# A change to a kernel

A Trainium2 kernel in raw Bass. Each change is traced through the code before it is run; then its result is given, and at the end why.

## The inputs

From the reference program:

~~~python
D_MODEL = 1024
BATCH = 1
SEQ = 1024
DEPTH = 1
GRID_W = 64
MIX_WIDTH = D_MODEL
NA_HEADS = 8
NA_HEAD_DIM = 64
NA_WIDTH = NA_HEADS * NA_HEAD_DIM
NA_WIN_R = 8
NA_WIN_C = 16
NA_QCB = 16
NA_KCB = 32
NA_NCB = GRID_W // NA_QCB
HG_HEADS = 4
HG_DK = 128
HG_DV = 128
HG_FDIM = HG_HEADS * HG_DK
HG_WIDTH = HG_HEADS * HG_DV
HG_CHUNK = 64
D_FF = 4 * D_MODEL
RMS_EPS = 1e-6
SPLIT_SIZES = (NA_WIDTH, NA_WIDTH, NA_WIDTH, HG_FDIM, HG_FDIM, HG_FDIM, HG_WIDTH, HG_WIDTH)
D_IN_PROJ = 3 * NA_WIDTH + 3 * HG_FDIM + 2 * HG_WIDTH
kernel_name = "hybrid_natten_hgrn2_encoder_block"
_drawn_inputs = setup_inputs
def setup_inputs(seed: int = 0) -> dict:
    key = jax.random.key(seed)
    ks = jax.random.split(key, 14)
    f32 = jnp.float32
    nrm = lambda k, shape, s: jax.random.normal(k, shape, f32) * s
    return {
        "x": jax.random.normal(ks[0], (BATCH, SEQ, D_MODEL), f32),
        "w_in": nrm(ks[1], (DEPTH, D_MODEL, D_IN_PROJ), D_MODEL ** -0.5),
        "w_out": nrm(ks[2], (DEPTH, MIX_WIDTH, D_MODEL), MIX_WIDTH ** -0.5),
        "attn_norm_w": 1.0 + nrm(ks[3], (DEPTH, D_MODEL), 0.02),
        "mlp_norm_w": 1.0 + nrm(ks[4], (DEPTH, D_MODEL), 0.02),
        "q_norm_w": 1.0 + nrm(ks[5], (DEPTH, NA_HEAD_DIM), 0.02),
        "k_norm_w": 1.0 + nrm(ks[6], (DEPTH, NA_HEAD_DIM), 0.02),
        "rpb": nrm(ks[7], (DEPTH, NA_HEADS, 2 * NA_WIN_R - 1, 2 * NA_WIN_C - 1), 0.02),
        "hg_norm_w": 1.0 + nrm(ks[8], (DEPTH, HG_DV), 0.02),
        "lb_fwd": 1.0 + nrm(ks[9], (DEPTH + 1, HG_FDIM), 0.1),
        "lb_bwd": 1.0 + nrm(ks[10], (DEPTH + 1, HG_FDIM), 0.1),
        "w_up": nrm(ks[11], (DEPTH, D_MODEL, D_FF), D_MODEL ** -0.5),
        "w_down": nrm(ks[12], (DEPTH, D_FF, D_MODEL), D_FF ** -0.5),
    }
def setup_inputs(seed=0):
    import zlib
    import numpy as np
    out = dict(_drawn_inputs(seed))
    spreads = {}
    factors = {'attn_norm_w': 3.204,
     'mlp_norm_w': 10.432,
     'q_norm_w': 8.0,
     'k_norm_w': 8.0,
     'rpb': 64.0,
     'hg_norm_w': 6.439}
    for name, (base, spread) in spreads.items():
        noise = np.random.default_rng([zlib.crc32(name.encode()), seed]).standard_normal(out[name].shape)
        drawn = base * np.exp(spread * noise) if base else spread * noise
        out[name] = __import__('jax').numpy.asarray(drawn.astype(out[name].dtype))
    for name, factor in factors.items():
        out[name] = (out[name] * factor).astype(out[name].dtype)
    return out
~~~

## The kernel

This version passes the check below. Parts that the changes do not touch are left out, as marked.

~~~python
from contextlib import ExitStack
import numpy as np
import concourse.bass as bass
from concourse import mybir
F32 = mybir.dt.float32
F32R = mybir.dt.float32r
U8 = mybir.dt.uint8
I32 = mybir.dt.int32
ALU = mybir.AluOpType
ACT = mybir.ActivationFunctionType
P = 128
D = 1024
S = 1024
KT = D // P
TT = S // P
HALF = 512
NA_HEADS, NA_DIM = 8, 64
PAIRS = NA_HEADS // 2
GRID = 64
NG, NB = 4, 4
BAND = 32
BAND_START = [0, 8, 24, 32]
# ... lines 23 to 37 left out
CHUNK = 128
NCH = S // CHUNK
HALVES = [1, 2, 4, 8, 16, 32, 64]
# ... lines 41 to 44 left out
GATE_MIN = -41.0
RING, STAGE = 4, 2
FBLK = 2
OUT_BLOCKS = KT // FBLK
UPS = 4 * D // (2 * P)
UP_ORDER = (1, 7, 5, 6, 2, 4, 3)
UP_SEQ = [(0, 1), (0, 2), (1, 1), (1, 2), (0, 7), (1, 7), (0, 5), (1, 5), (0, 6), (0, 4), (0, 3), (1, 6), (1, 4), (1, 3)]
UP_SEQ += [(j, p) for j in range(2, UPS) for p in UP_ORDER]
UP_AT = {jp: n for n, jp in enumerate(UP_SEQ)}
SUMMED = (7, 5, 6, 3)
# ... lines 55 to 61 stand in the diff
DOWN_SUMMED = (5, 6, 7, 4)
SLOTS = 14 * DOWNS
W_SLOTS = 4
# ... lines 65 to 67 left out
def shape_tables():
# ... lines 69 to 80 left out
    for k, n in enumerate([0, 1, 3]):
        first = np.clip(16 * n + c - 8, 0, GRID - 16) - BAND_START[n]
# ... lines 83 to 103 left out
TILES = weight_tiles()
N_IN = 32
N_TILES = len(TILES)
# ... lines 107 to 115 left out
UNITS = proj_units()
# ... lines 117 to 134 left out
    return sum((UNITS[i][0] in BY_ACT) == by_act for i in range(n + 1))
def hybrid_block(nc, x, w_in, w_out, attn_norm_w, mlp_norm_w, q_norm_w, k_norm_w, rpb, hg_norm_w,
                 lb_fwd, lb_bwd, w_up, w_down, tables, masks, out):
    ctx = ExitStack()
    with ctx:
# ... lines 140 to 142 left out
        def place(name, shape, dt, size=4):
            t = nc.alloc_sbuf_tensor_at(name, shape, dt, offset=at[0])
            at[0] += int(np.prod(shape[1:])) * size + 31 & ~31
            return t
        uT_hi = place("uT_hi", [P, KT, S], F32R)
        uT_lo = place("uT_lo", [P, KT, S], F32R)
        w_hi = place("w_hi", [P, RING, 1024], F32R)
        w_lo = place("w_lo", [P, RING, 1024], F32R)
        stage = place("stage", [P, STAGE, 1024], F32)
# ... lines 152 to 166 left out
        one_col = place("one_col", [P, 1], F32)
        work = at[0]
# ... lines 169 to 202 left out
        BWD, FWD = 0, 1
# ... lines 204 to 217 left out
        def chunk_queries(n, c):
            blocks = CHUNK // (2 * HALVES[n])
            return query_halves(n)[:, :, blocks * c:blocks * c + blocks, :].rearrange("p d b x -> p b d x")
        def group_queries(n, cg):
            blocks = S // (4 * HALVES[n])
            return query_halves(n)[:, :, blocks * cg:blocks * cg + blocks, :]
        def query_factor(n, cg):
            s, m = HALVES[n], S // HALVES[n]
            v = products(n)[:, 1:1 + 2 * (m - 1)].rearrange("p (d r) -> p d r", d=2)[:, :, 0:m - 1:2]
            blocks = m // 4
# ... lines 228 to 240 left out
        def changing_factor(n):
            s, m = HALVES[n], S // HALVES[n]
            if n == NHALF - 1:
                return products(n)[:, 0:m:2].unsqueeze(2).unsqueeze(3).to_broadcast([P, m // 2, 1, s])
            v = products(n)[:, 0:2 * (m + 3)].rearrange("p (d r) -> p d r", d=2)[:, :, 0:m:4]
            return v.rearrange("p d b -> p b d").unsqueeze(3).to_broadcast([P, m // 4, 2, s])
        def chunk_decay(d, c):
            return decay[NHALF][:, NCH * d + c:NCH * d + c + 1]
        at[0] = work
# ... lines 250 to 256 stand in the diff
        first = int(nc.sbuf_base) + 31 & ~31
        set_of = {p: over(f"set{p}", [P, 2, 4, HALF], F32R, place_)
# ... lines 259 to 280 stand in the diff
            f, at_ = {1: (0, 0), 7: (0, 0), 6: (0, 0), 3: (0, 0), 2: (0, HALF), 5: (1, 0), 4: (1, HALF)}[p]
            return up_raw(j, f)[:, at_:at_ + HALF]
        def down_raw(sub, l, j):
            t = (stage, raw_b)[l][:, :, :] if sub % 3 == 0 else (raw_1, raw_2)[sub % 3 - 1][:, 2 * l:2 * l + 2, :]
            return t[:, :, HALF * j:HALF * j + HALF]
        def down_operand(m):
            big, s, q = m // 14, m % 14 // 2, m % 2
# ... lines 288 to 294 stand in the diff
        A11, S1, S2, S4, S3, A12, A22, A21 = range(8)
        na_back = nc.alloc_sbuf_tensor_at("na_back", [P, PAIRS, S], F32, offset=work + TT * 512 * 4)
        assert max(end_attention + 8192, end_hgrn, end_mlp) <= int(nc.sbuf_usable_end), (
            end_attention, end_hgrn, end_mlp, int(nc.sbuf_usable_end))
        bank = [ctx.enter_context(nc.psum_tensor(f"bank{i}", [P, HALF], F32)) for i in range(8)]
        v_dram = [nc.dram_tensor(f"v_dram{i}", [S, 512], F32).ap() for i in range(2)]
        na_dram = nc.dram_tensor("na_dram", [PAIRS * P, S], F32).ap()
# ... lines 302 to 307 left out
        w_load = [sem(f"w_load{i}") for i in range(STAGE)]
        w_split = sem("w_split")
        w_used = sem("w_used")
# ... lines 311 to 317 left out
        proj_done = sem("proj_done")
# ... lines 319 to 361 left out
        m_lo = sem("m_lo")
        down_done = sem("down_done")
        added = sem("added")
        row_load = sem("row_load")
        h_store = sem("h_store")
        y_turned = sem("y_turned")
# ... lines 368 to 375 left out
        x_lo = sem("x_lo")
        up_done = sem("up_done")
        up_used = sem("up_used")
        p1_kept = sem("p1_kept")
        u2_done = sem("u2_done")
        u3_done = sem("u3_done")
        c11_taken = sem("c11_taken")
        c22_taken = sem("c22_taken")
# ... lines 384 to 395 left out
        b_hi = sem("b_hi")
# ... lines 397 to 402 left out
        resid_load = [sem(f"resid_load{t}") for t in range(TT)]
# ... lines 404 to 407 left out
        cleared = sem("cleared")
        def count(r, per_turn, n):
# ... lines 410 to 416 stand in the diff
                return up_used, 7 * UPS - 6 + 2 * m
            return down_used, m - 3
# ... lines 419 to 443 left out
        def out_bank(i, bank0):
            return bank[bank0 + (i + 2) % 4]
        def uT_bank(n):
            return bank[4 + n % 4]
        def mixer_tile(k):
            return na_back[:, k, :] if k < PAIRS else h_v[:, :, P * (k - PAIRS):P * (k - PAIRS) + P]
# ... lines 450 to 459 left out
        def _(sp):
# ... lines 461 to 497 left out
            for n, (kind, where) in enumerate(TILES):
# ... lines 499 to 526 left out
                if n >= STAGE:
                    sp.wait_ge(w_split, 2 * (n - STAGE + 1))
                dst = stage[:, n % STAGE, :]
                if kind == "in":
                    sp.dma_start(dst.rearrange("p (k c) -> p k c", k=KT),
                                 w_in_v[:, :, where:where + P]).then_inc(w_load[n % STAGE], 16)
                else:
                    sp.dma_start(dst, w_out_v[where]).then_inc(w_load[n % STAGE], 16)
            def load_up(j):
                for f in range(2):
# ... lines 537 to 543 stand in the diff
                    sp.dma_start(up_raw(j, f).rearrange("p (k c) -> p k c", k=KT),
                                 w_up_v[:, :, col:col + P]).then_inc(x_raw[2 * (j % 2) + f], 16)
            def store_acts(j, i):
                if i in (A11, A12, A22):
                    sp.wait_ge(squared[i], j + 1)
# ... lines 549 to 563 stand in the diff
                    t = (stage, raw_b)[l][:, :, :] if sub % 3 == 0 else (raw_1, raw_2)[sub % 3 - 1][:, 2 * l:2 * l + 2, :]
                    sp.dma_start(t, w_down_v[sub, l]).then_inc(v_raw[sub % 3][l], 16)
            def load_acts(m):
# ... lines 567 to 598 stand in the diff
            load_acc(1)
            load_down(2)
            for m in range(4, SLOTS):
                if m == 6:
                    for i in (S1, S3, S2, S4):
                        store_acts(UPS - 1, i)
# ... lines 605 to 621 left out
        def _(pool):
            def split(i, loaded, used, turn):
# ... lines 624 to 626 left out
                pool.tensor_tensor(w_hi[:, i, :], stage[:, i % STAGE, :],
                                   one_col[:, 0:1].to_broadcast([P, 1024]), ALU.mult).then_inc(w_split, 1)
                pool.wait_ge(w_split, turn + 1)
                pool.tensor_tensor(w_lo[:, i, :], stage[:, i % STAGE, :], w_hi[:, i, :].bitcast(F32),
                                   ALU.subtract).then_inc(w_split, 1)
            pool.wait_ge(ready_cols, 2)
            for i in range(RING):
                split(i, 16 * (i // STAGE + 1), None, 2 * i)
            def split_turns(first, end):
                with pool.Fori(first, end, 1) as r:
# ... lines 637 to 644 stand in the diff
                    pool.wait_ge(x_raw[2 * (j % 2) + 1], 16 * (j // 2 + 1))
                    pool.wait_ge(x_lo, UP_AT[(j, 1)] + 1)
                    pool.tensor_tensor(here, here, up_operand(j, 5), ALU.subtract).then_inc(x_sum, 1)
                elif p == 5:
                    pool.wait_ge(x_sum, SUMS[(j, 7)])
                    pool.tensor_tensor(here, here, up_operand(j, 4), ALU.add).then_inc(x_sum, 1)
                elif p == 6:
                    pool.wait_ge(x_lo, UP_AT[(j, 7)] + 1)
                    pool.tensor_tensor(here, up_operand(j, 4), here, ALU.subtract).then_inc(x_sum, 1)
# ... lines 654 to 661 stand in the diff
                low, high = u_tok[:, t, 0:HALF], u_tok[:, 4 + t, 0:HALF]
                pool.tensor_tensor(low, high, low, ALU.subtract).then_inc(t13_sum, 1)
# ... lines 664 to 677 stand in the diff
            own = [0]
            def step(ins):
                ins.then_inc(act_own, 1)
                own[0] += 1
                act.wait_ge(act_own, own[0])
            def rms(norm, t):
                if norm == 0:
                    src, scratch = x_tok, vs[:, :, :, :].rearrange("p a b c -> p (a b c)")
                else:
                    src, scratch = resid, u_tok[:, t, :]
                step(act.activation(scratch, src[:, t, :], ACT.Square, accum_out=ssq[:, norm, t:t + 1]))
                step(act.activation(rstd[:, norm, t:t + 1], ssq[:, norm, t:t + 1], ACT.Ln,
                                    scale=1.0 / D, bias=eps_col[:, 0:1]))
                act.activation(rstd[:, norm, t:t + 1], rstd[:, norm, t:t + 1], ACT.Exp,
                               scale=-0.5).then_inc(sq_done, 1)
            def take_uT(norm, n):
                k, half = n % KT, n // KT
# ... lines 695 to 833 left out
            def mixer_hi(b):
                if b == 0:
# ... lines 836 to 846 stand in the diff
                        act.activation(dst, mixer_tile(FBLK * b + f), ACT.Copy).then_inc(m_hi, 1)
            def take_set(g):
                act.wait_ge(y_turned, g + 1)
                if SETS[g // 4] == 5:
                    act.wait_ge(h_store, 16 * TT)
                if SETS[g // 4] == 4:
                    act.wait_ge(t4_sum, 4)
                act.activation(set_part(SETS[g // 4], 0, g % 4), bank[SET_BANK[g]][:, :], ACT.Copy).then_inc(y_hi, 1)
            def up_weights(n):
                j, p = UP_SEQ[n]
                if p in SUMMED:
                    act.wait_ge(x_sum, SUMS[(j, p)])
                else:
                    act.wait_ge(x_raw[2 * (j % 2) + (p == 4)], 16 * (j // 2 + 1))
                act.wait_ge(*up_freed(n))
                act.activation(ring_part(w_hi, n), up_operand(j, p), ACT.Copy).then_inc(x_hi, 1)
# ... lines 863 to 869 stand in the diff
                act.wait_ge(up_done, UP_AT[(j, 2)] + 1)
                if j:
                    act.wait_ge(a_store[A11], 16 * j)
                    act.wait_ge(a_sum, 4 * j - 2)
                act.activation(abuf[:, A11, :], bank[4 * (j % 2)][:, :], ACT.Relu).then_inc(c11_taken, 1)
                act.wait_ge(c11_taken, j + 1)
                act.activation(abuf[:, A11, :], abuf[:, A11, :], ACT.Square).then_inc(squared[A11], 1)
            def square(j, i):
                act.wait_ge({A22: c22_taken, A12: c21_taken, A21: c12_taken}[i], j + 1)
# ... lines 879 to 882 left out
            def down_weights(m):
                big, s, q = m // 14, m % 14 // 2, m % 2
                sub = 2 * big + q
                if DOWN_ORDER[s] in DOWN_SUMMED:
                    act.wait_ge(v_sum, sums_of(m))
                else:
                    act.wait_ge(v_raw[sub % 3][int(DOWN_ORDER[s] != 1)], 16 * (sub // 3 + 1))
                act.wait_ge(*slot_freed(m))
                act.activation(down_slot(w_hi, m), down_operand(m), ACT.Copy).then_inc(v_hi_done, 1)
            def down_acts(m):
                act.wait_ge(b_raw[m % 4], 16 * (m // 4 + 1))
                if m < 4:
# ... lines 895 to 901 stand in the diff
                if t == 4:
                    act.wait_ge(norm_load, 16)
                    for n in range(KT):
                        take_uT(0, n)
                act.wait_ge(x_load[t], 16)
                rms(0, t)
            for dst, a, b in ((na_mask[:, :, :, :].rearrange("p s r c -> p (s r c)"), M_NA, M_END),
                              (hg_mask[:, :, :].rearrange("p l i -> p (l i)"), M_HG, M_NA)):
                act.dma_start(dst.bitcast(I32), masks[:, a // 4:b // 4]).then_inc(mask_load, 16)
# ... lines 911 to 974 left out
            for n in last:
                unit(n)
# ... lines 977 to 1009 stand in the diff
            up_weights(16)
            square(0, A12)
            up_weights(17)
            square(0, A21)
            up_weights(18)
            take_c11(1)
            square(1, A22)
            up_weights(19)
            square(1, A12)
            up_weights(20)
            for j in range(2, UPS):
                square(j - 1, A21)
                keep_p1(j)
# ... lines 1023 to 1038 stand in the diff
            for m in range(2, SLOTS):
                down_weights(m)
                down_acts(m)
        @block.vector
        def _(dve):
            own = [0]
            def step(ins):
                ins.then_inc(dve_own, 1)
                own[0] += 1
                dve.wait_ge(dve_own, own[0])
            def normalise_tokens(norm, t):
                dve.wait_ge(sq_done, TT * norm + t + 1)
                if norm == 0:
                    dve.tensor_scalar(x_tok[:, t, :], x_tok[:, t, :], rstd[:, 0, t:t + 1], None, ALU.mult).then_inc(u_ready, 1)
                else:
                    dve.wait_ge(row_load, 16)
                    dve.scalar_tensor_tensor(u_tok[:, t, :], resid[:, t, :], rstd[:, 1, t:t + 1], w_row[:, :],
                                             ALU.mult, ALU.mult).then_inc(u_ready, 1)
            def take_set(g):
                dve.wait_ge(y_hi, g + 1)
                if SETS[g // 4] == 3:
                    dve.wait_ge(h_store, 16 * TT)
                p, k = SETS[g // 4], g % 4
                dve.tensor_tensor(set_part(p, 1, k), bank[SET_BANK[g]][:, :], set_part(p, 0, k).bitcast(F32),
                                  ALU.subtract).then_inc(y_lo, 1)
            def take_uT(norm, n):
                k, half = n % KT, n // KT
# ... lines 1066 to 1074 left out
            def clamp_gate(n):
                kind = UNITS[n][0]
                if kind in ("ff", "fb", "hg"):
# ... lines 1078 to 1081 left out
                    ins = dve.tensor_scalar(gate_t[:, :], bank[n % 2][:, :], GATE_MIN, None, ALU.max)
# ... lines 1083 to 1209 left out
            def chain_states(h):
# ... lines 1211 to 1213 left out
                for d in range(2):
                    for j in range(2):
                        chunks = (((0, 1, 2, 3), (4, 5, 6)), ((7, 6, 5, 4), (3, 2, 1)))[d][j]
                        dve.wait_ge(upd_done, 4 * h + 2 * d + j + 1)
                        for k, c in enumerate(chunks):
                            src = bank[4 + 2 * d + j][:, P * k:P * k + P]
                            dst = state[:, d, c - d, :]
                            if c == (0, 7)[d]:
                                ins = dve.tensor_copy(dst, src)
                            else:
                                last = state[:, d, c - 1 if d == 0 else c, :]
                                ins = dve.scalar_tensor_tensor(dst, last, chunk_decay(1 - d, c), src, ALU.mult, ALU.add)
# ... lines 1226 to 1229 left out
            def head_result(h):
                for part in range(2):
                    n = 2 * h + part
                    dve.wait_ge(o_rs, n + 1)
                    y = mixer_tile(PAIRS + h)[:, 4 * part:4 * part + 4, :]
                    dve.scalar_tensor_tensor(y, bank[6 + part][:, :].rearrange("p (c i) -> p c i", i=P), gnorm[:, 0:1],
                                             tmp[:, part, :].rearrange("p (c i) -> p c i", i=P),
                                             ALU.mult, ALU.mult).then_inc(o_norm, 1)
            def mixer_lo(b):
# ... lines 1239 to 1245 stand in the diff
            dve.memset(eps_col[:, :], EPS).then_inc(ready_cols, 1)
            dve.memset(one_col[:, :], 1.0).then_inc(ready_cols, 1)
            for t in range(TT):
                if t == 4:
                    dve.wait_ge(norm_load, 16)
                    for n in range(KT):
# ... lines 1252 to 1322 left out
            mixer_lo(0)
# ... lines 1324 to 1326 left out
            for part in range(2):
                gated_part(HG_HEADS - 1, part)
            def add_bank(i, bank0):
# ... lines 1330 to 1362 stand in the diff
                dve.wait_ge(up_done, UP_AT[(j, 6)] + 1)
# ... lines 1364 to 1374 stand in the diff
                if j:
                    dve.wait_ge(a_store[A12], 16 * j)
                dve.tensor_tensor(abuf[:, A12, :], u2[:, j % 2, :], b[2][:, :], ALU.add).then_inc(c21_taken, 1)
                dve.wait_ge(up_done, UP_AT[(j, 3)] + 1)
                dve.tensor_tensor(abuf[:, A21, :], u2[:, j % 2, :], b[3][:, :], ALU.add).then_inc(c12_taken, 1)
            def act_sums(j):
                a = [abuf[:, i, :] for i in range(8)]
# ... lines 1382 to 1392 left out
            def down_weights(m):
                big, s, q = m // 14, m % 14 // 2, m % 2
                sub = 2 * big + q
                here = down_operand(m)
                b12, b21, b22 = down_raw(sub, 0, 1), down_raw(sub, 1, 0), down_raw(sub, 1, 1)
                if DOWN_ORDER[s] == 5:
                    dve.wait_ge(v_lo_done, m - 1)
                    dve.tensor_tensor(here, b12, here, ALU.subtract).then_inc(v_sum, 1)
                elif DOWN_ORDER[s] == 6:
                    dve.wait_ge(v_raw[sub % 3][1], 16 * (sub // 3 + 1))
                    dve.wait_ge(v_lo_done, m - 1)
                    dve.tensor_tensor(here, b22, here, ALU.subtract).then_inc(v_sum, 1)
                elif DOWN_ORDER[s] == 7:
                    dve.wait_ge(v_sum, sums_of(m) - 4)
                    dve.tensor_tensor(here, b22, here, ALU.subtract).then_inc(v_sum, 1)
                elif DOWN_ORDER[s] == 4:
                    dve.wait_ge(v_lo_done, m - 1)
                    dve.tensor_tensor(here, b21, here, ALU.subtract).then_inc(v_sum, 1)
                dve.wait_ge(v_hi_done, m + 1)
                dve.tensor_tensor(down_slot(w_lo, m), here, down_slot(w_hi, m).bitcast(F32),
                                   ALU.subtract).then_inc(v_lo_done, 1)
            up_results(0)
# ... lines 1415 to 1423 stand in the diff
            for m in range(0, SLOTS, 2):
                for n in (m + 2, m + 3):
                    if n < SLOTS:
                        down_weights(n)
# ... lines 1428 to 1438 left out
        def _(pe):
# ... lines 1440 to 1443 left out
            ring = (w_hi, w_lo)
            uT = (uT_hi, uT_lo)
            def transpose_tokens(n):
                k, half = n % KT, n // KT
# ... lines 1448 to 1451 left out
                for t in range(4):
                    ins = pe.transpose(b[:, P * t:P * t + P], x_tok[:, 4 * half + t, P * k:P * k + P], ident)
                ins.then_inc(uT_done, 1)
            def turn_set(g):
                p, k = SETS[g // 4], g % 4
                t0, col = {1: (0, 0), 2: (0, HALF), 7: (4, 0), 5: (0, 0), 3: (4, HALF), 6: (0, 0), 4: (0, HALF)}[p]
                if p in (1, 2):
                    pe.wait_ge(u_ready, TT + 4)
                elif p == 3:
                    pe.wait_ge(u_ready, TT + 8)
                elif p == 6:
                    pe.wait_ge(t2_sum, 4)
                elif p == 4:
                    pe.wait_ge(t4_sum, 4)
                else:
                    pe.wait_ge(t13_sum, 8)
                before = [i for i in range(g) if SET_BANK[i] == SET_BANK[g]]
                if before:
                    pe.wait_ge(y_lo, before[-1] + 1)
# ... lines 1471 to 1477 stand in the diff
                ins.then_inc(y_turned, 1)
            def projection(n, ks=range(KT)):
                kind, what, part = UNITS[n]
# ... lines 1481 to 1487 left out
                if kind in ("v", "hv"):
# ... lines 1489 to 1492 left out
                    for k in ks:
                        a = [t[:, k, P * part:P * part + P] for t in uT]
                        w = [t[:, r:r + 2, P * k:P * k + P] for t in ring]
                        dst = b[:, 0:256]
                        first = pe.matmul(dst, a[0], w[0], start=k == 0, stop=False)
# ... lines 1498 to 1500 left out
                        ins = pe.matmul(dst, a[1], w[0], start=False, stop=k == KT - 1)
                else:
# ... lines 1503 to 1506 left out
                    for k in ks:
                        w = [t[:, r, P * k:P * k + P] for t in ring]
                        u = [t[:, k, part * HALF:part * HALF + HALF] for t in uT]
                        first = pe.matmul(b[:, :], w[0], u[0], start=k == 0, stop=False)
# ... lines 1511 to 1513 left out
                        ins = pe.matmul(b[:, :], w[1], u[0], start=False, stop=k == KT - 1)
# ... lines 1515 to 1668 left out
            for h in range(HG_HEADS):
                for i in range(PIECES):
# ... lines 1671 to 1676 left out
                    elif i == 8:
                        chunk_products(h, lambda q: take_steps(steps[len(steps) * q // 4:len(steps) * (q + 1) // 4]))
# ... lines 1679 to 1711 stand in the diff
                if j < 2:
                    pe.wait_ge(y_lo, 4 * SETS.index(p) + 4)
                if p == 2:
                    pe.wait_ge(p1_kept, j + 1)
                elif p == 4:
                    pe.wait_ge(u3_done, j + 1)
                elif p == 3:
                    pe.wait_ge(c22_taken, j + 1)
# ... lines 1720 to 1739 stand in the diff
                big, s, q = m // 14, m % 14 // 2, m % 2
                chain = DOWN_ORDER[s] in (5, 3, 2)
                pe.wait_ge(v_lo_done, m + 1)
                pe.wait_ge(b_lo, m + 1)
                for t in range(4):
# ... lines 1745 to 1751 left out
                    dst = bank[4 * chain + t][:, :]
                    for k in range(2):
# ... lines 1754 to 1756 left out
                        first = pe.matmul(dst, a[0], w[0], start=start, stop=False, skip_group_check=True)
# ... lines 1758 to 1760 left out
                        ins = pe.matmul(dst, a[1], w[0], start=False, stop=q == 1 and k == 1, skip_group_check=True)
# ... lines 1762 to 1785 left out
~~~

## The check

Each version is built for the chip and then run in the instruction-level simulator with its race detector on. The run must end, and the outputs must be finite and agree with the reference within bounds. A version can fail by a data race, a semaphore race, a deadlock, NaN or inf, wrong values, a read of memory that it has not written, or a refusal by the build. The simulator fills memory that was never written with NaN and refuses most reads of bytes that still belong to an earlier tile. The race detector takes semaphore waits and drains, with what follows from them, as order. Queue order serves between TensorE's matmuls and transposes, except in the row-tile case below; on another engine it does not order a compute instruction's write after an earlier compute instruction's read, whatever the distance. It also counts as data races, when nothing orders them, two engines on one PSUM bank and 32-partition quadrant, reads included; two matmuls from different row tiles of one tiling mode into one bank and quadrant; and two Pool instructions in which different Q7 cores both read or both write the same 16 partitions, the cores being counted from each operand's start partition. A wait on an engine's compute instruction covers its earlier compute instructions. Most reads of SBUF or PSUM bytes last written under another tensor's name are refused, padding included.

## Change 1, to the kernel above

~~~diff
--- before.py
+++ after.py
@@ -55,7 +55,9 @@
 SUMS = {jp: sum(p in SUMMED for _, p in UP_SEQ[:n + 1]) for n, jp in enumerate(UP_SEQ)}
 SETS = (1, 2, 7, 5, 3, 6, 4)
 SET_BANK = (4, 5, 6, 7, 4, 5, 6, 7, 1, 5, 3, 7, 1, 5, 0, 1, 5, 0, 1, 5, 0, 1, 5, 0, 5, 0, 5, 0)
-SET_IN = {(1, 1): 2, (1, 2): 3, (1, 7): 4, (0, 5): 5, (1, 5): 6}
+TURNED_AT = {(1, 1, 2): 8, (1, 1, 3): 9, (1, 2, 0): 10, (1, 2, 1): 11, (1, 2, 2): 12, (1, 2, 3): 13, (0, 7, 0): 14,
+             (0, 7, 1): 15, (0, 7, 2): 16, (0, 7, 3): 17, (1, 7, 0): 18, (1, 7, 1): 19, (0, 5, 2): 20, (0, 5, 3): 21,
+             (1, 5, 0): 22, (1, 5, 1): 23, (0, 6, 0): 24, (0, 6, 1): 25, (0, 6, 2): 26, (0, 6, 3): 27}
 UP_BANK = {1: 0, 2: 0, 6: 1, 7: 2, 4: 2, 5: 3, 3: 3}
 DOWNS = 4
 DOWN_ORDER = (1, 5, 6, 3, 7, 2, 4)
@@ -250,7 +252,7 @@
         u_tok = place("u_tok", [P, TT, D], F32)
         acts = place("acts", [P, 2, 2, FBLK, S], F32R)
         resid = place("resid", [P, TT, D], F32)
-        u3 = place("u3", [P, HALF], F32)
+        w_row = place("w_row", [P, D], F32)
         end_mlp = at[0]
         def over(name, shape, dt, offset):
             return nc.alloc_sbuf_tensor_at(name, shape, dt, offset=offset)
@@ -259,22 +261,24 @@
                   for p, place_ in ((1, first), (6, first + 16384), (7, first + 32768), (2, first + 49152),
                                     (5, work + 81920), (3, work + 65536))}
         set_4 = over("set4", [P, 8, D], F32R, work)
-        w_row = over("w_row", [P, D], F32, first + 16384)
         raw_b = over("raw_b", [P, 2, D], F32, work + 32768)
         s1 = over("s1", [P, 2, HALF], F32, work + 40960)
         u2 = over("u2", [P, 2, HALF], F32, work + 45056)
+        mixed = [acts[:, 0], over("mixed1", [P, 2, FBLK, S], F32R, first + 49152),
+                 over("mixed2", [P, 2, FBLK, S], F32R, first + 16384), acts[:, 1]]
+        w_late = over("w_late", [P, FBLK, 2, D], F32R, first + 32768)
         abuf = over("abuf", [P, 8, HALF], F32, work + 49152)
         a_split = over("a_split", [P, 4, 2, D], F32R, first)
-        a_raw = over("a_raw", [P, 4, D], F32, work + 81920)
+        a_raw = over("a_raw", [P, 4, 2, D], F32, work)[:, :, :, HALF:D]
         raw_1 = over("raw_1", [P, 4, D], F32, first + 32768)
-        raw_2 = over("raw_2", [P, 4, D], F32, work)
+        raw_2 = over("raw_2", [P, 4, D], F32, work + 81920)
         acc = (over("acc_a", [P, 4, D], F32, first + 49152), over("acc_b", [P, 4, D], F32, work + 65536))
         def set_part(p, lo, k):
             if p == 4:
                 return set_4[:, 4 * lo + k, 0:HALF]
             return set_of[p][:, lo, k, :]
         def ring_part(t, n):
-            return t[:, n % 8 // 2, HALF * (n % 2):HALF * (n % 2) + HALF]
+            return t[:, (n + 4) % 8 // 2, HALF * (n % 2):HALF * (n % 2) + HALF]
         def up_raw(j, f):
             return (stage if j % 2 == 0 else raw_b)[:, f, :]
         def up_operand(j, p):
@@ -288,7 +292,9 @@
             l, j = {1: (0, 0), 5: (0, 0), 6: (0, 0), 4: (0, 0), 3: (1, 1), 7: (0, 1), 2: (1, 0)}[DOWN_ORDER[s]]
             return down_raw(2 * big + q, l, j)
         def down_slot(t, m):
-            return t[:, m % 4, :].rearrange("p (k c) -> p k c", k=2)
+            return t[:, (m + 2) % 4, :].rearrange("p (k c) -> p k c", k=2)
+        def split_of(m, lo):
+            return a_split[:, m % 4, lo, :].rearrange("p (k c) -> p k c", k=2)
         def acc_part(p, t):
             i, half = {0: (0, 0), 1: (1, 1), 2: (0, 1), 3: (0, 1), 4: (1, 1), 5: (0, 0), 6: (1, 0)}[p]
             return acc[i][:, t, HALF * half:HALF * half + HALF]
@@ -410,7 +416,7 @@
             return n if r is None else r * per_turn + n
         def up_freed(n):
             if n < 8:
-                return w_used, N_TILES - 2 if n < 4 else N_TILES
+                return w_used, N_TILES - 4 if n < 4 else N_TILES
             return up_used, n - 7
         def slot_freed(m):
             if m < 4:
@@ -537,7 +543,7 @@
                     if j == 0:
                         sp.wait_ge(w_split, 2 * (N_TILES - 1 + f))
                     elif j == 1:
-                        sp.wait_ge(down_done, 16 * (OUT_BLOCKS - 1))
+                        sp.wait_ge(down_done, 16)
                     else:
                         sp.wait_ge(x_lo, UP_AT[(j - 2, (3, 4)[f])] + 1)
                     col = (2 * j + f) * P
@@ -549,15 +555,15 @@
                 else:
                     sp.wait_ge(a_sum, 4 * j + {S1: 1, S3: 2, S2: 3, S4: 4}[i])
                 sp.dma_start(a_v[j, i], abuf[:, i, :]).then_inc(a_store[i], 16)
-            def load_down(sub):
-                for l in range(2):
+            def load_down(sub, halves=(0, 1)):
+                for l in halves:
                     if sub == 0:
                         j = UPS - 2 + l
                         sp.wait_ge(x_lo, max(UP_AT[(j, 3)], UP_AT[(j, 4)]) + 1)
                     elif sub == 1:
                         sp.wait_ge(up_used, UP_AT[(UPS - 1, 7)] + 1)
                     elif sub == 2:
-                        sp.wait_ge(up_used, UP_AT[(UPS - 1, 4)] + 1)
+                        sp.wait_ge(up_used, UP_AT[(UPS - 1, 5)] + 1)
                     else:
                         big, q = divmod(sub - 3, 2)
                         sp.wait_ge(v_lo_done, 14 * big + 12 + q + 1)
@@ -567,32 +573,36 @@
                 big, s, q = m // 14, m % 14 // 2, m % 2
                 j = 4 * big + 2 * q
                 if m < 4:
-                    sp.wait_ge(up_used, UP_AT[(UPS - 1, 5)] + 1)
+                    sp.wait_ge(y_turned, 28)
                 else:
                     sp.wait_ge(b_lo, m - 3)
                 sp.wait_ge(a_store[s], 16 * (j + 2))
-                sp.dma_start(a_raw[:, m % 4, :].rearrange("p (k c) -> p k c", k=2),
+                sp.dma_start(a_raw[:, m % 4, :, :],
                              a_v[j:j + 2, s].rearrange("k p c -> p k c")).then_inc(b_raw[m % 4], 16)
             def load_acc(i):
                 sp.wait_ge(up_used, UP_AT[(UPS - 1, (2, 3)[i])] + 1)
                 sp.wait_ge(h_store, 16 * TT)
                 sp.dma_start(acc[i][:, :, :], h_v_[4 * i:4 * i + 4].rearrange("t p d -> p t d")).then_inc(acc_load[i], 16)
             load_up(0)
-            sp.wait_ge(proj_done, len(UNITS))
             sp.dma_start(w_row[:, :], mlp_norm_w[0, :].partition_broadcast(P)).then_inc(row_load, 16)
             load_up(1)
             for t in range(TT):
-                sp.wait_ge(added, 16 * (OUT_BLOCKS - 1) + 2 * t + 2)
+                sp.wait_ge(added, 32 + 2 * t + 2)
                 sp.dma_start(h_v_[t], resid[:, t, :]).then_inc(h_store, 16)
             for j in range(UPS - 1):
                 if j + 2 < UPS:
                     load_up(j + 2)
-                for i in (A22, A11, A12, S1, S3, S2, S4):
+                if j == UPS - 2:
+                    load_down(0, (0,))
+                    for m in range(4):
+                        load_acts(m)
+                for i in (A22, A11, A12):
                     store_acts(j, i)
-            load_down(0)
+                if j == UPS - 2:
+                    load_down(0, (1,))
+                for i in (S1, S3, S2, S4):
+                    store_acts(j, i)
             load_down(1)
-            for m in range(4):
-                load_acts(m)
             load_acc(0)
             for i in (A22, A11, A12):
                 store_acts(UPS - 1, i)
@@ -637,8 +647,20 @@
                     for i in range(RING):
                         split(i, r * (16 * RING // STAGE) + 16 * (i // STAGE + 1),
                               r * RING + (i + 1 - RING), r * (2 * RING) + 2 * i)
-            split_turns(1, N_TILES // RING)
-            def up_weights(n):
+            split_turns(1, N_TILES // RING - 1)
+            for n in range(N_TILES - 4, N_TILES):
+                pool.wait_ge(w_load[n % STAGE], 16 * (n // STAGE + 1))
+                if n < N_TILES - 2:
+                    pool.wait_ge(w_used, n + 1 - RING)
+                    hi, lo = w_hi[:, n % RING, :], w_lo[:, n % RING, :]
+                else:
+                    pool.wait_ge(proj_done, len(UNITS))
+                    hi, lo = w_late[:, n % 2, 0, :], w_late[:, n % 2, 1, :]
+                pool.tensor_tensor(hi, stage[:, n % STAGE, :], one_col[:, 0:1].to_broadcast([P, 1024]),
+                                   ALU.mult).then_inc(w_split, 1)
+                pool.wait_ge(w_split, 2 * n + 1)
+                pool.tensor_tensor(lo, stage[:, n % STAGE, :], hi.bitcast(F32), ALU.subtract).then_inc(w_split, 1)
+            def up_sum(n):
                 j, p = UP_SEQ[n]
                 here = up_operand(j, p)
                 if p == 7:
@@ -654,8 +676,9 @@
                 elif p == 3:
                     pool.wait_ge(x_lo, UP_AT[(j, 6)] + 1)
                     pool.tensor_tensor(here, up_operand(j, 2), here, ALU.subtract).then_inc(x_sum, 1)
+            def up_lo(n):
                 pool.wait_ge(x_hi, n + 1)
-                pool.tensor_tensor(ring_part(w_lo, n), here, ring_part(w_hi, n).bitcast(F32), ALU.subtract).then_inc(x_lo, 1)
+                pool.tensor_tensor(ring_part(w_lo, n), up_operand(*UP_SEQ[n]), ring_part(w_hi, n).bitcast(F32), ALU.subtract).then_inc(x_lo, 1)
             def token_sums(t):
                 pool.wait_ge(u_ready, TT + 4 + t + 1)
                 pool.wait_ge(y_turned, 4)
@@ -664,14 +687,20 @@
                 pool.wait_ge(t13_sum, 2 * t + 1)
                 pool.tensor_tensor(high, u_tok[:, 4 + t, HALF:D], high, ALU.subtract).then_inc(t13_sum, 1)
             for n in range(4):
-                up_weights(n)
-            for t in range(4):
+                up_lo(n)
+            for t in range(3):
                 token_sums(t)
-            for n in range(4, 7 * UPS):
-                up_weights(n)
+            up_sum(4)
+            up_sum(5)
+            token_sums(3)
+            up_lo(4)
+            up_lo(5)
+            for n in range(6, 7 * UPS):
+                up_sum(n)
+                up_lo(n)
             for m in range(SLOTS):
                 pool.wait_ge(b_hi, m + 1)
-                pool.tensor_tensor(a_split[:, m % 4, 1, :], a_raw[:, m % 4, :], a_split[:, m % 4, 0, :].bitcast(F32),
+                pool.tensor_tensor(split_of(m, 1), a_raw[:, m % 4, :, :], split_of(m, 0).bitcast(F32),
                                    ALU.subtract).then_inc(b_lo, 1)
         @block.scalar
         def _(act):
@@ -836,11 +865,11 @@
                     act.wait_ge(kT_done, 4 * HG_HEADS)
                     act.wait_ge(na_load, 16)
                 if b == 1:
+                    act.wait_ge(proj_done, len(UNITS))
+                if b == 2:
                     act.wait_ge(y_done, 2 * HG_HEADS)
-                if b >= 2:
-                    act.wait_ge(down_done, 16 * (b - 1))
                 for f in range(FBLK):
-                    dst = acts[:, b % 2, 0, f, :]
+                    dst = mixed[b][:, 0, f, :]
                     if b >= 2:
                         act.activation(dst.rearrange("p (c i) -> p c i", i=P), mixer_tile(FBLK * b + f), ACT.Copy).then_inc(m_hi, 1)
                     else:
@@ -863,7 +892,7 @@
             def keep_p1(j):
                 act.wait_ge(up_done, UP_AT[(j, 1)] + 1)
                 if j >= 2:
-                    act.wait_ge(u2_done, j - 1)
+                    act.wait_ge(c22_taken, j - 1)
                 act.activation(s1[:, j % 2, :], bank[4 * (j % 2)][:, :], ACT.Copy).then_inc(p1_kept, 1)
             rects = [0]
             def take_c11(j):
@@ -895,7 +924,7 @@
                     act.wait_ge(up_used, UP_AT[(UPS - 1, 1 if m < 2 else 6)] + 1)
                 else:
                     act.wait_ge(down_used, m - 3)
-                act.activation(a_split[:, m % 4, 0, :], a_raw[:, m % 4, :], ACT.Copy).then_inc(b_hi, 1)
+                act.activation(split_of(m, 0), a_raw[:, m % 4, :, :], ACT.Copy).then_inc(b_hi, 1)
             act.preload_act_table_set("natural_log_exp_and_others")
             act.wait_ge(ready_cols, 2)
             for t in range(TT):
@@ -977,33 +1006,38 @@
             head_roots(HG_HEADS - 1)
             for b in range(1, OUT_BLOCKS):
                 mixer_hi(b)
+            for n in range(4):
+                up_weights(n)
             for t in range(TT):
-                for g in {5: (0, 1), 6: range(2, KT)}.get(t, ()):
+                act.wait_ge(added, 32 + 2 * t + 2)
+                rms(1, t)
+                for g in {4: range(4), 5: range(4, 8)}.get(t, ()):
                     take_set(g)
-                act.wait_ge(added, 16 * (OUT_BLOCKS - 1) + 2 * t + 2)
-                rms(1, t)
-                if t == 3:
-                    for n in range(4):
-                        up_weights(n)
             keep_p1(0)
-            for n in range(4, 6):
-                up_weights(n)
+            up_weights(4)
+            up_weights(5)
             take_c11(0)
             for g in range(8, 12):
                 take_set(g)
             keep_p1(1)
             for g in range(12, 16):
                 take_set(g)
-            for n in range(6, 12):
-                up_weights(n)
+            up_weights(6)
+            up_weights(7)
             for g in range(16, 20):
                 take_set(g)
-            up_weights(12)
+            up_weights(8)
+            up_weights(9)
             for g in range(20, 24):
                 take_set(g)
-            up_weights(13)
+            up_weights(10)
+            up_weights(11)
             for g in range(24, 28):
                 take_set(g)
+            up_weights(12)
+            up_weights(13)
+            up_weights(14)
+            up_weights(15)
             up_weights(14)
             up_weights(15)
             square(0, A22)
@@ -1023,16 +1057,17 @@
                 for k in range(7):
                     if j + 1 < UPS:
                         up_weights(7 * (j + 1) + k)
+                    if j + 1 == UPS and k == 1:
+                        down_weights(0)
+                        down_acts(0)
+                    if j + 1 == UPS and k == 2:
+                        down_acts(1)
                     if k == 3:
-                        if j + 1 == UPS:
-                            down_weights(0)
-                            down_weights(1)
                         square(j, A22)
-                        if j + 1 == UPS:
-                            down_acts(0)
-                            down_acts(1)
                     if k == 4:
                         take_c11(j)
+                        if j + 1 == UPS:
+                            down_weights(1)
                     if k == 5:
                         square(j, A12)
             square(UPS - 1, A21)
@@ -1239,7 +1274,7 @@
                 for f in range(FBLK):
                     k = FBLK * b + f
                     dve.wait_ge(m_hi, k + 1)
-                    hi, lo, src = acts[:, b % 2, 0, f, :], acts[:, b % 2, 1, f, :], mixer_tile(k)
+                    hi, lo, src = mixed[b][:, 0, f, :], mixed[b][:, 1, f, :], mixer_tile(k)
                     if b >= 2:
                         hi, lo = (a.rearrange("p (c i) -> p c i", i=P) for a in (hi, lo))
                     dve.tensor_tensor(lo, src, hi.bitcast(F32), ALU.subtract).then_inc(m_lo, 1)
@@ -1330,33 +1365,34 @@
                 t, half = divmod(i, 2)
                 r = resid[:, t, half * HALF:half * HALF + HALF]
                 dve.tensor_tensor(r, r, out_bank(i, bank0)[:, :], ALU.add).then_inc(added, 1)
-            for b in range(OUT_BLOCKS):
-                for i in range(2 * TT):
-                    if b == 0 and i % 2 == 0:
-                        dve.wait_ge(resid_load[i // 2], 16)
-                    if b + 1 < OUT_BLOCKS and i == 8:
-                        mixer_lo(b + 1)
-                    dve.wait_ge(down_done, 16 * b + i + 1)
-                    if b:
-                        dve.wait_ge(added, 16 * (b - 1) + i + 1)
-                    add_bank(i, 0)
-                    if b == OUT_BLOCKS - 1 and i >= 3 and i % 2 and i < 2 * TT - 1:
-                        normalise_tokens(1, (i - 3) // 2)
-                    if b == OUT_BLOCKS - 1 and i >= 11:
-                        take_set(i - 11)
-            for t in range(TT - 2, TT):
-                normalise_tokens(1, t)
-            for g in range(5, 16):
+            for n in range(3 * 2 * TT):
+                i = n % (2 * TT)
+                if n < 2 * TT and i % 2 == 0:
+                    dve.wait_ge(resid_load[i // 2], 16)
+                if n in (8, 20, 26):
+                    mixer_lo({8: 1, 20: 2, 26: 3}[n])
+                dve.wait_ge(down_done, n + 1)
+                if n >= 16:
+                    dve.wait_ge(added, n - 15)
+                add_bank(i, 0)
+                if n >= 34 and i % 2 == 0:
+                    normalise_tokens(1, i // 2 - 1)
+                for g in {41: (0, 1), 42: (2, 3), 43: (4, 5), 44: (6, 7)}.get(n, ()):
+                    take_set(g)
+            normalise_tokens(1, TT - 1)
+            for g in range(8, 16):
                 take_set(g)
             dve.wait_ge(y_turned, 16)
             for t in range(4):
                 low = u_tok[:, t, 0:HALF]
                 dve.tensor_tensor(low, u_tok[:, 4 + t, HALF:D], low, ALU.subtract).then_inc(t2_sum, 1)
+            for g in range(16, 20):
+                take_set(g)
             for t in range(4):
                 dve.wait_ge(t2_sum, t + 1)
                 high = u_tok[:, t, HALF:D]
                 dve.tensor_tensor(high, high, u_tok[:, t, 0:HALF], ALU.subtract).then_inc(t4_sum, 1)
-            for g in range(16, 28):
+            for g in range(20, 28):
                 take_set(g)
             def up_results(j):
                 b = [bank[4 * (j % 2) + i] for i in range(4)]
@@ -1364,11 +1400,12 @@
                 dve.wait_ge(p1_kept, j + 1)
                 dve.tensor_tensor(u2[:, j % 2, :], s1[:, j % 2, :], b[1][:, :], ALU.add).then_inc(u2_done, 1)
                 dve.wait_ge(u2_done, j + 1)
-                dve.tensor_tensor(u3[:, :], u2[:, j % 2, :], b[2][:, :], ALU.add).then_inc(u3_done, 1)
+                u3 = s1[:, j % 2, :]
+                dve.tensor_tensor(u3, u2[:, j % 2, :], b[2][:, :], ALU.add).then_inc(u3_done, 1)
                 dve.wait_ge(u3_done, j + 1)
                 if j:
                     dve.wait_ge(a_store[A22], 16 * j)
-                dve.tensor_tensor(abuf[:, A22, :], u3[:, :], b[3][:, :], ALU.add).then_inc(c22_taken, 1)
+                dve.tensor_tensor(abuf[:, A22, :], u3, b[3][:, :], ALU.add).then_inc(c22_taken, 1)
             def up_last_results(j):
                 b = [bank[4 * (j % 2) + i] for i in range(4)]
                 dve.wait_ge(up_done, UP_AT[(j, 4)] + 1)
@@ -1415,9 +1452,10 @@
             up_last_results(0)
             act_sums(0)
             for j in range(1, UPS):
+                if j == UPS - 1:
+                    down_weights(0)
                 up_results(j)
                 if j == UPS - 1:
-                    down_weights(0)
                     down_weights(1)
                 up_last_results(j)
                 act_sums(j)
@@ -1471,7 +1509,7 @@
                 elif SET_BANK[g] == 0:
                     pe.wait_ge(c11_taken, 1)
                 elif SET_BANK[g] < 4:
-                    pe.wait_ge(added, 16 * OUT_BLOCKS)
+                    pe.wait_ge(added, 48)
                 for t in range(4):
                     at_ = col + P * k
                     ins = pe.transpose(bank[SET_BANK[g]][:, P * t:P * t + P], u_tok[:, t0 + t, at_:at_ + P], ident)
@@ -1679,33 +1717,35 @@
                     else:
                         take_steps(steps)
                         head_outputs(h)
-            def add_product(i, turn, place, bank0, finished, free):
+            def add_product(i, blocks, finished, free):
                 t, half = divmod(i, 2)
                 pe.wait_ge(added, free)
-                dst = out_bank(i, bank0)[:, :]
-                for f in range(FBLK):
-                    a = [acts[:, turn, x_, f, P * t:P * t + P] for x_ in range(2)]
-                    w = [x_[:, place + f, half * HALF:half * HALF + HALF] for x_ in ring]
-                    first = pe.matmul(dst, a[0], w[0], start=f == 0, stop=False)
-                    if f == 0 and finished:
-                        first.then_inc(w_used, finished)
-                    pe.matmul(dst, a[0], w[1], start=False, stop=False)
-                    ins = pe.matmul(dst, a[1], w[0], start=False, stop=f == FBLK - 1)
+                dst = out_bank(i, 0)[:, :]
+                for b in blocks:
+                    for f in range(FBLK):
+                        a = [mixed[b][:, x_, f, P * t:P * t + P] for x_ in range(2)]
+                        if b < 3:
+                            w = [x_[:, FBLK * b % RING + f, half * HALF:half * HALF + HALF] for x_ in ring]
+                        else:
+                            w = [w_late[:, f, x_, half * HALF:half * HALF + HALF] for x_ in range(2)]
+                        start, stop = (b, f) == (blocks[0], 0), (b, f) == (blocks[-1], FBLK - 1)
+                        first = pe.matmul(dst, a[0], w[0], start=start, stop=False)
+                        if start and finished:
+                            first.then_inc(w_used, finished)
+                        pe.matmul(dst, a[0], w[1], start=False, stop=False)
+                        ins = pe.matmul(dst, a[1], w[0], start=False, stop=stop)
                 ins.then_inc(down_done, 1)
-            for b in range(OUT_BLOCKS):
-                pe.wait_ge(w_split, 2 * (N_IN + FBLK * (b + 1)))
-                pe.wait_ge(m_lo, FBLK * (b + 1))
+            for n, blocks in enumerate(((0,), (1,), (2, 3))):
+                pe.wait_ge(w_split, 2 * (N_IN + FBLK * (blocks[-1] + 1)))
+                pe.wait_ge(m_lo, FBLK * (blocks[-1] + 1))
                 for i in range(2 * TT):
-                    if b == 0 and i == 2:
+                    if n == 0 and i == 2:
                         pe.wait_ge(*freed(len(UNITS) - 1))
-                    if b == 0 and i == 1:
+                    if n == 0 and i == 1:
                         head_means(HG_HEADS - 1)
-                    add_product(i, b % 2, FBLK * b % RING, 0, (1 if b == 0 else FBLK) if i == 0 else 0,
-                                max(16 * b + i - 3, 0))
-                    if b == OUT_BLOCKS - 1 and i >= 10:
-                        turn_set(i - 10)
-            turn_set(6)
-            turn_set(7)
+                    add_product(i, blocks, (1, FBLK, FBLK)[n] if i == 0 else 0, max(16 * n + i - 3, 0))
+                    for g in {(2, 9): (0, 1), (2, 10): (2, 3), (2, 11): (4, 5), (2, 12): (6, 7)}.get((n, i), ()):
+                        turn_set(g)
             def up_product(n):
                 j, p = UP_SEQ[n]
                 pe.wait_ge(x_lo, n + 1)
@@ -1720,20 +1760,20 @@
                 elif j >= 2:
                     pe.wait_ge({1: c11_taken, 6: u2_done, 7: c21_taken, 5: c12_taken}[p], j - 1)
                 elif j == 0:
-                    pe.wait_ge(added, 16 * OUT_BLOCKS - (p == 1))
+                    pe.wait_ge(added, 48 - (p == 1))
                 dst = bank[4 * (j % 2) + UP_BANK[p]][:, :]
                 for k in range(4):
                     w = [ring_part(t, n)[:, P * k:P * k + P] for t in ring]
                     u = [set_part(p, x_, k) for x_ in range(2)]
                     first = pe.matmul(dst, w[0], u[0], start=k == 0 and p in (1, 5, 6, 7), stop=False, skip_group_check=True)
                     if k == 0:
-                        first.then_inc(*((up_used, 1) if n else (w_used, FBLK)))
+                        first.then_inc(*((up_used, 1) if n else (w_used, 2 * FBLK)))
                     pe.matmul(dst, w[0], u[1], start=False, stop=False, skip_group_check=True)
                     ins = pe.matmul(dst, w[1], u[0], start=False, stop=k == 3, skip_group_check=True)
                     if k == 3:
                         ins.then_inc(up_done, 1)
-                    if (j, p) in SET_IN:
-                        turn_set(4 * SET_IN[(j, p)] + k)
+                    if (j, p, k) in TURNED_AT:
+                        turn_set(TURNED_AT[(j, p, k)])
             for n in range(7 * UPS):
                 up_product(n)
             for m in range(SLOTS):
~~~

### Trace

1. Hunks in order.
- `SET_IN` becomes `TURNED_AT`, keyed by (j, p, k).
- `u3` is dropped and `w_row` gets its own place.
- `mixed`, `w_late`, a strided `a_raw` and a moved `raw_2` are added. `ring_part` and `down_slot` are rotated, and `split_of` is new.
- `up_freed` now waits for `N_TILES - 4`.
- SP: waits of `load_up(1)`, `load_down` and `load_acts`, the wait ahead of the `w_row` load, and the `added` threshold.
- Pool: the last four weight tiles are unrolled, and `up_weights` is divided into `up_sum` and `up_lo`.
- ACT: `mixer_hi`, `keep_p1`, `down_acts`, and the order of `up_weights`/`take_set` before `square(0, A22)`, plus the last-turn order.
- DVE: 48 additions instead of 64, a new order of sets, and `u3` inside `s1`.
- PE: `add_product` over blocks, `TURNED_AT`, and `w_used` +4.

2. Output products. With `N_IN = 32` and two tiles per block over four blocks, `N_TILES` is 40. `w_used` gets 1, 2 and 2 at the starts of n = 0, 1, 2. The last value is 36, as blocks 0 and 1 are then finished. `up_product(0)` adds `2 * FBLK` = 4, giving 40. `up_weights(0..3)` waits for 36 and writes `(n + 4) % 8 // 2` = 2, 2, 3, 3, the slots of tiles 34 and 35 (block 1). `up_weights(4..7)` writes slots 0 and 1 (tiles 36 and 37, block 2) and waits for 40. Both counts fit.

3. Do the new aliases over uT collide? `mixed1` (first+49152) is 2·2·1024·4 = 16384 bytes, and ACT waits `proj_done, len(UNITS)` first. `mixed2` (first+16384) follows on the same queue after that wait. `w_late` (first+32768) is written by Pool after the same wait. Set 2 over `mixed1` is written by ACT after `y_turned >= 5`, and `turn_set(4)` stands on PE behind all block-1 matmuls. Set 7 over `w_late` needs `y_turned >= 9`, from `up_product` 2. Both close.

4. Is there a cycle among the first sets? DVE n = 41 adds (`added` = 42) and then takes sets 0 and 1. ACT at t = 4 waits `added >= 32 + 10 = 42`, then takes sets 0 to 3. DVE n = 43 adds to 44 before sets 4 and 5, and ACT t = 5 waits for 44. PE's turns at i = 9 wait `u_ready` 12, reached at n = 40 by `normalise_tokens(1, 3)`, which needs only i = 8. No cycle.

5. Later turns. (0, 6) is product 8 and waits for `y_lo` 24. Sets 20 to 23 are turned at products 6 and 7. ACT has issued `up_weights` 8 and 9 before `take_set(20..23)`. `up_freed(9)` asks `up_used >= 2`, so this moves on. `take_set(24..27)` waits for product 8's turns, whose weights are already issued.

6. ACT's sequence after `take_set(24..27)`. The added lines are `up_weights(12)`, `up_weights(13)`, `up_weights(14)`, `up_weights(15)`. The unchanged lines directly below are `up_weights(14)` and `up_weights(15)`. Is this a misread of the diff? The header gives 38 new lines for the hunk. Counting from `head_roots` to `square(0, A22)` gives 38 with both pairs present. The sequence is therefore 12, 13, 14, 15, 14, 15, then later `up_weights(16)`.

7. What does the second pair do? `UP_SEQ[14]` = (2, 1) and `UP_SEQ[15]` = (2, 7). The second `up_weights(14)` waits `x_raw[0] >= 32`, already met, and `up_used >= 7`, already met. It writes `ring_part(w_hi, 14)`: (18 % 8) // 2 = slot 1, columns 0 to 511, and raises `x_hi` to 17. The second `up_weights(15)` waits `x_sum >= SUMS[(2, 7)]` and `up_used >= 8`, both met by the first. It writes slot 1, columns 512 to 1023, and `x_hi` becomes 18.

8. Who reads these bytes? Pool's `up_lo(14)` reads `w_hi` part 14. ACT's first `up_weights(15)` waits for the `x_sum` of `up_sum(15)`, and that instruction waits `x_lo >= UP_AT[(2, 1)] + 1` = 15. The Pool read of part 14 is thus ordered before the second write. That one closes.

9. Part 15: Pool's `up_lo(15)` waits `x_hi >= 16`, raised by the first `up_weights(15)`, and then reads `ring_part(w_hi, 15)`. ACT's second write of that part waits for nothing that follows this read: `x_sum` at `SUMS[(2, 7)]` precedes it and `up_used >= 8` concerns product 8. ACT write against Pool read is unordered.

10. PE: `up_product(14)` waits `x_lo >= 15` and reads `w_hi` part 14. ACT's second write would need `up_used >= 15` to be behind it, but it asks only 7. That is also unordered. Its source `up_operand(2, 1)` is `up_raw(2, 0)[:, 0:512]`, which `up_sum(15)` has by then overwritten with the p = 7 difference, so product 14 could take wrong weights too.

11. Counts afterwards. `up_lo(16)` waits `x_hi >= 17`, which the second `up_weights(14)` meets. It reads `w_hi` part 16 before ACT's real `up_weights(16)` writes it. The semaphore runs two ahead for all remaining n, so each later Pool read of `w_hi` is unguarded against ACT's write. Extra increments never block a `wait_ge`, so this alone does not hang. `x_hi` is raised only by ACT in queue order, so there is no semaphore race by different increments.

12. Other places, briefly. `u3` as `s1[:, j % 2, :]`: `keep_p1(j)` now waits `c22_taken >= j - 1`, covering the last read of `u3` two turns back. DVE writes it after `u2_done >= j + 1`, closing its own read of `s1`. `a_raw` has shape [P, 4, 2, 512] and matches `split_of`'s [P, 2, 512]. `raw_2` at work+81920 sits over set 5, and `load_down(2)` waits for the start of the product after (UPS-1, 5). These close.

13. Weighing. The repeated `up_weights(14)`/`up_weights(15)` leaves ACT writes of `w_hi` unordered with Pool and PE reads on every schedule. Wrong values would follow, but the race detector should meet the unordered accesses first. Neither the first-set turns nor the later ones traced above show a hang before that point. The forecast is a data race on `w_hi`.

Verdict before the run: it fails with a data race (chance of passing: 2 in 100).

### Result

The version deadlocked.

~~~text
DeadlockException: Deadlock detected!
simulate(): machine quiescent with 36 timeline(s) still parked — deadlock:
  core 0 I-1094: parked on SemWait { wait: SyncWait { sync_type: semaphore, id: 184, ant_name: Some("x_hi"), wait_mode: sem_ge_imm, wait_value: Some(7), wait_reg: None }, receive_overhead_ns: 35 }
  core 0 I-11287: parked on SemWait { wait: SyncWait { sync_type: semaphore, id: 188, ant_name: Some("p1_kept"), wait_mode: sem_ge_imm, wait_value: Some(2), wait_reg: None }, receive_overhead_ns: 29 }
[cut]
~~~

## Trying a fix

Pool's `up_lo(6)` waits for `x_hi` 7; ACT has raised only 6. The wait for `p1_kept` 2 is PE's, in `up_product(3)`, (1, 2): DVE cannot yet have reached `up_results(1)`. Change 1 turns sets 8 and 9 in product 2 but 10 to 13 inside product 3, after that wait. ACT still ran `take_set(8..11)` before `keep_p1(1)`, so `take_set(10)` waits for `y_turned` 11: a cycle through the `TURNED_AT` entries (1, 2, 0) and (1, 2, 1). `keep_p1(1)` must precede `take_set(10)`. It needs only `up_done` 3, from product 2, whose turns need no set from 8 on, so it can follow `take_c11(0)`, leaving the new turn schedule intact. Separately, steps 6 to 11 correctly identify the repeated `up_weights(14)`, `up_weights(15)`; one pair must go.

~~~diff
--- before.py
+++ after.py
@@ -1018,7 +1018,7 @@
             up_weights(5)
             take_c11(0)
+            keep_p1(1)
             for g in range(8, 12):
                 take_set(g)
-            keep_p1(1)
             for g in range(12, 16):
                 take_set(g)
@@ -1037,6 +1037,4 @@
             up_weights(12)
             up_weights(13)
-            up_weights(14)
-            up_weights(15)
             up_weights(14)
             up_weights(15)
~~~

Product 2 raises `up_done` to 3 without set 8 being taken, so `keep_p1(1)` frees product 3 and its turns. Sets 12 to 27 then recount without a cycle, each bank's `y_lo` wait being for a set whose turn comes earlier. One pair of weights restores `x_hi` to n + 1. The main risk is a hidden race, likely around `w_row`, whose new place and earlier load may meet left-out head work; the last turn's order recounts as sound. Chance of passing: 77 in 100.

The patched version passed the check.

The pass confirms that the moved `keep_p1(1)` cures the cycle; it was not run on a chip. `TURNED_AT` keeps its schedule. `take_set(8)` now stands behind the last matmul of product 2, where it could follow that product's `k` = 2 turn. Directly after `take_set(9)` would also do. No run tested the hunk for the repeated pair alone. The risk named for `w_row`, a guess at left-out lines, did not show.

## Why change 1 failed

The rule comes from the code: a wait blocks what follows it on its queue, so an instruction that frees a product must not stand behind a wait for a turn made inside that product. Before the change `SET_IN` gave (1, 1) the index 2, so sets 8 to 11 were all turned in product (1, 1). A chip would hang too, since the Trainium skill's page on debugging hangs names unsatisfiable semaphore waits as a cause.

The trace in hindsight. Step 5 is where it went wrong. It began with set 20, and step 4 had covered only sets 0 to 7. Step 13 then said of "the later ones traced above" that they showed no hang, though the turns of sets 10 to 19 were never traced; step 3 had touched only the turn of set 8. Setting `TURNED_AT` beside the wait at the head of each product and ACT's order would have shown the cycle.

Steps 6 to 11 found a real slip, and the patched version has the pair `up_weights(14)`, `up_weights(15)` once. The repeated pair stood on ACT behind the blocked wait, so the predicted race was not reached. "On every schedule" in step 13 was wrong for the same reason: no schedule gets there.

To carry over. When transposes are moved into a later product, check for each moved set that no engine waits for it in its queue ahead of an instruction that this product waits for, directly or through another engine, before that turn; here it is `keep_p1(1)`. Place any later fault behind the first blocked wait before ranking it.
